# A change to a kernel

A Trainium2 kernel in Tile. Each change is traced through the code before it is run; then its result is given, and at the end why.

## The inputs

From the reference program:

~~~python
D_MODEL = 1024
BATCH = 1
SEQ = 256
DEPTH = 2
GRID_W = 64
CTX_LEN = 256
N_MIXERS = 3
EPS = 1e-6
ROPE_BASE = 10000.0
Q_BLOCK = 128
N_MOD = 6
MLA_HEADS = 8
MLA_NOPE = 128
MLA_ROPE = 64
MLA_V = 128
MLA_Q_RANK = 384
MLA_KV_RANK = 256
HG_HEADS = 8
HG_DK = D_MODEL // HG_HEADS
HG_DV = D_MODEL // HG_HEADS
HG_CHUNK = 64
DF_HEADS = 8
DF_DQK = D_MODEL // (2 * DF_HEADS)
DF_DV = 2 * DF_DQK
D_FF = -(-(8 * D_MODEL) // (3 * 256)) * 256
N_MLA = (DEPTH + N_MIXERS - 1) // N_MIXERS
N_HG = (DEPTH + N_MIXERS - 2) // N_MIXERS
N_DF = DEPTH // N_MIXERS
A_HEADS = 8
A_KV_HEADS = 2
A_GROUP = A_HEADS // A_KV_HEADS
A_HEAD_DIM = 64
A_WIDTH = A_HEADS * A_HEAD_DIM
A_KV_WIDTH = A_KV_HEADS * A_HEAD_DIM
A_SCALE = A_HEAD_DIM ** -0.5
ROPE_THETA = 10000.0
ROPE_FREQS = A_HEAD_DIM // 4
B_GROUPS = 4
B_WIDTH = D_MODEL // 2
B_GROUP_DIM = B_WIDTH // B_GROUPS
POOL_WINDOWS = (2, 4, 8, 16)
EVEN_IN = A_WIDTH + 2 * A_KV_WIDTH + B_WIDTH
EVEN_OUT = A_WIDTH + B_WIDTH
C_HEADS = 16
def setup_inputs(seed=0):
    out = dict(first_inputs(seed))
    for name, value in second_inputs(seed + 1).items():
        if name != "x":
            out[name + "_2"] = value
    return out
def setup_inputs(seed=0):
    import zlib
    import numpy as np
    out = dict(_drawn_inputs(seed))
    spreads = {}
    factors = {'norm1_w': 4.713,
     'norm2_w': 5.658,
     'mla_q_norm_w': 8.0,
     'mla_kv_norm_w': 8.0,
     'mla_qn_w': 8.0,
     'mla_qr_w': 8.0,
     'mla_kn_w': 8.0,
     'mla_kr_w': 8.0,
     'hg_o_norm_w': 25.567,
     'a_q_gain_2': 64.0,
     'a_k_gain_2': 63.711,
     'na_rel_bias_2': 27.593,
     'moe_b_group_2': 64.0,
     'moe_b_expert_2': 58.384,
     'ctx_2': 4.573,
     'c_ctx_2': 5.497,
     'ada_b_2': 8.0,
     'norm_mix_g_2': 6.349,
     'norm_ffn_g_2': 8.0,
     'pool_w_2': 4.028,
     'pool_scale_2': 8.0,
     'odd_w_in_2': 3.927,
     'odd_w_out_2': 3.906,
     'moe_w_group_2': 6.681,
     'moe_w_expert_2': 6.608,
     'moe_w1_2': 6.276,
     'moe_w3_2': 5.834,
     'moe_w2_2': 5.814}
    for name, (base, spread) in spreads.items():
        noise = np.random.default_rng([zlib.crc32(name.encode()), seed]).standard_normal(out[name].shape)
        drawn = base * np.exp(spread * noise) if base else spread * noise
        out[name] = jnp.asarray(drawn.astype(out[name].dtype))
    for name, factor in factors.items():
        out[name] = (out[name] * factor).astype(out[name].dtype)
    return out
~~~

## The kernel

This version passes the check below. Parts that the changes do not touch are left out, as marked.

~~~python
import math
from contextlib import ExitStack, contextmanager
import numpy as np
import concourse.bass as bass
import concourse.tile as tile
from concourse import mybir
F32 = mybir.dt.float32
F32R = mybir.dt.float32r
I32 = mybir.dt.int32
AF = mybir.ActivationFunctionType
ALU = mybir.AluOpType
AX = mybir.AxisListType
PSUM = bass.MemoryType.PSUM
P = 128
D = 1024
NC = 8
T = 512
S = 256
# ... lines 19 to 31 left out
        return np.ascontiguousarray(np.concatenate(self.parts, axis=1))
# ... lines 33 to 42 left out
def consts():
# ... lines 44 to 68 left out
    ang = np.concatenate([ar, ar, ac, ac], -1).T
    ang = np.concatenate([ang, ang], 0)
# ... lines 71 to 84 stand in the diff
    c.add("e32", np.tile(np.arange(32, dtype=f), (P, 1)))
    c.add("d32", np.tile(32 - np.arange(32, dtype=f), (P, 1)))
# ... lines 87 to 102 left out
def pack(w, mc):
    k, m = w.shape
    kc = k // P
    return np.ascontiguousarray(
        w.reshape(kc, P, m // (P * mc), mc * P).transpose(2, 1, 0, 3).reshape(m // (P * mc), P, kc * mc * P)
    )
# ... lines 109 to 141 left out
def layout(i):
# ... lines 143 to 151 left out
    a["x1"] = np.ascontiguousarray(np.concatenate([feat(i["ctx"][0]), feat(i["x"][0])], 2))
    a["ctx2"] = np.ascontiguousarray(feat(i["ctx_2"][0]))
# ... lines 154 to 160 stand in the diff
    a["mla_uk"] = pack(np.ascontiguousarray(w[:, :, :128]).reshape(256, 1024), 8)
    a["mla_uv"] = pack(np.ascontiguousarray(w[:, :, 128:]).reshape(256, 1024), 8)
    a["mla_o"] = pack(i["mla_w_o"][0], 2)
# ... lines 164 to 198 left out
class Net:
    def __init__(self, tc, I, out, cat, sat, ctx, stages=99, tap=None):
        self.tc, self.nc, self.I, self.out = tc, tc.nc, I, out
# ... lines 202 to 205 left out
        self.cpool = pool("cpool", 1)
        self.sm = pool("sm", 16)
# ... lines 208 to 214 stand in the diff
    def dense(self, name):
        tc = self.tc
        with tc.tile_pool(name=f"ck{name}", bufs=self.CK) as self.ck:
            with tc.tile_pool(name=f"w{name}", bufs=2) as self.wpool:
                yield
# ... lines 220 to 227 left out
    def c(self, name):
        o, n = self.cat[name]
        return self.cst[:, o : o + n]
    def s(self, name):
        o, n = self.sat[name]
        return self.sml[:, o : o + n]
    def chunk(self, dt=F32, shape=(P, 512), name="ck"):
        return self.ck.tile(list(shape), dt, tag="ck", name=name)
# ... lines 236 to 238 left out
    def ps(self, name="ps"):
        return self.psum.tile([P, 512], F32, tag="ps", name=name)
    def raw(self, key, pool=None):
        if key in self.ready:
# ... lines 243 to 251 left out
    def split_w(self, key):
        r = self.raw(key)
# ... lines 254 to 256 left out
        self.nc.scalar.copy(h, r)
        self.nc.vector.tensor_tensor(l, r, h.bitcast(F32), op=ALU.subtract)
        return h, l
    def tick(self, n=1):
        for _ in range(n):
# ... lines 262 to 270 stand in the diff
        self.nc.scalar.copy(h[:, :n], src)
        (eng or self.nc.vector).tensor_tensor(l[:, :n], src, h[:, :n].bitcast(F32), op=ALU.subtract)
        return h, l
    def mm3(self, out, w, a, start, stop):
        mm = self.nc.tensor.matmul
        mm(out, w[0], a[0], start=start, stop=False)
        mm(out, w[0], a[1], start=False, stop=False)
        mm(out, w[1], a[0], start=False, stop=stop)
    def linear(self, keys, kc, mc, acts, sl, consume, first=0):
        n = sl.stop - sl.start
        for u, key in enumerate(keys):
            h, l = self.split_w(key)
            hv = h.rearrange("p (k m) -> p k m", k=kc)
            lv = l.rearrange("p (k m) -> p k m", k=kc)
            for m in range(mc):
                ps = self.ps()
                ms = slice(m * P, (m + 1) * P)
                for k in range(kc):
                    self.mm3(
                        ps[:, :n],
                        (hv[:, k, ms], lv[:, k, ms]),
                        (acts[k][0][:, sl], acts[k][1][:, sl]),
                        k == 0,
# ... lines 294 to 301 stand in the diff
        r = self.chunk(name="r")[:rows, :n]
        q = self.chunk(name="q")[:rows, :n]
# ... lines 304 to 310 left out
    def full_rstd(self, chunks, n):
        nc = self.nc
        s1 = self.ps("s1")
        for k, x in enumerate(chunks):
            sq = self.chunk(name="sq")
            nc.scalar.activation(sq[:, :n], x, AF.Square)
            j = k % 4
            nc.tensor.matmul(s1[32 * j : 32 * j + 32, :n], self.c("ones")[:, :32], sq[:, :n], start=k < 4, stop=k >= 4)
        e = self.chunk(name="s1s")
        nc.scalar.copy(e[:, :n], s1[:, :n])
        nt = n // P
        s2 = self.ps("s2")
        for t in range(nt):
            nc.tensor.matmul(
# ... lines 325 to 330 stand in the diff
                s3[:, t * P : (t + 1) * P],
                y[:, t : t + 1].broadcast_to([P, P]),
                self.c("ident"),
                start=True,
                stop=True,
# ... lines 336 to 341 stand in the diff
        st = self.sm.tile([P, 3, 32], F32, tag="rq", name="rq", bufs=2)
        v, y, q = (st[:, i, :n] for i in range(3))
        V.tensor_scalar(v, src, ninv, EPS, op0=ALU.mult, op1=ALU.add)
# ... lines 345 to 353 left out
    def modulated(self, mod, normw, m_shift, m_scale, segs, sl, keep=False):
        nc = self.nc
        n = sl.stop - sl.start
        A = self.sm.tile([P, 16], F32, tag="modA", name="modA", bufs=2)
# ... lines 358 to 368 left out
        for k in range(NC):
# ... lines 370 to 381 left out
            out.append(t if keep else self.split(t[:, :n], n, eng))
        return out
    def gated_add(self, k, ps, mod, m, segs, sl):
        for cs, row in segs:
            x = self.X[:, k, sl.start + cs.start : sl.start + cs.stop]
            self.nc.vector.scalar_tensor_tensor(
                x, ps[:, cs], self.m(mod, m, row)[:, k : k + 1], x, op0=ALU.mult, op1=ALU.add
            )
# ... lines 390 to 395 stand in the diff
        nc.sync.dma_start(self.sml[:], I["smalls"])
        nc.sync.dma_start(self.cst[:], I["consts"])
        nc.sync.dma_start(self.X[:], I["x1"])
        self.selr = self.cpool.tile([P, 4, P], F32R, name="selr")
        nc.scalar.copy(self.selr[:], self.raw(("sel",)).rearrange("p (a b) -> p a b", a=4))
# ... lines 401 to 410 left out
    def ada(self, blk, l, bias, banks=range(3)):
        nc = self.nc
        name = "ada1" if blk == 0 else "ada2"
# ... lines 414 to 419 stand in the diff
                for j in range(4):
                    nc.tensor.matmul(
                        ps[32 * j : 32 * j + 32, :],
                        self.cs[:, blk, k, :],
# ... lines 424 to 430 left out
            nc.scalar.copy(e[:], ps[:])
            tp = self.ps("adat")
            for b in range(4):
                nc.tensor.transpose(tp[:, b * P : (b + 1) * P], e[:, b * P : (b + 1) * P], self.c("ident"))
            tv = tp[:].rearrange("p (b j r) -> p r j b", b=4, j=4)
            for row in range(2):
                nc.vector.tensor_tensor(
                    mod[:, row].rearrange("p (j b) -> p j b", j=4),
                    tv[:, row],
# ... lines 440 to 445 stand in the diff
        self.nc.scalar.activation(sq[:, :n], src, AF.Square)
        return sq[:, :n]
    def sum_row(self, ps, j, r, sq, start, stop, half=False, n=512):
        w = self.c("halfcol" if half else "onecol")[:, 31 - r : 63 - r]
        self.nc.tensor.matmul(ps[32 * j : 32 * j + 32, :n], w, sq, start=start, stop=stop)
    def spread(self, R, j, r, n=512):
        ps = self.ps("spread")
        w = self.selr[32 * j : 32 * j + 32, r, :]
        self.nc.tensor.matmul(ps[:, :n], w, R[0][32 * j : 32 * j + 32, :n], start=True, stop=False)
        self.nc.tensor.matmul(ps[:, :n], w, R[1][32 * j : 32 * j + 32, :n], start=False, stop=True)
        return ps
    def rows_rstd(self, ps, col, rows=P, n=512):
        r = self.rstd(ps[:rows, :n], self.c("ninv")[:rows, col : col + 1], rows, n)
        h = self.chunk(F32R, name="rh")
        l = self.chunk(F32R, name="rl")
        self.nc.scalar.copy(h[:rows, :n], r)
        self.nc.vector.tensor_tensor(l[:rows, :n], r, h[:rows, :n].bitcast(F32), op=ALU.subtract)
        return h, l
    def rope(self, t):
        nc = self.nc
        x = t[:, S:T]
        ps = self.ps("rot")
        nc.tensor.matmul(ps[:, :S], self.c("rot"), x, start=True, stop=True)
        y = self.chunk(name="ry")
        nc.vector.tensor_tensor(y[:, :S], ps[:, :S], self.c("sin"), op=ALU.mult)
        nc.vector.tensor_tensor(x, x, self.c("cos"), op=ALU.mult)
        nc.vector.tensor_tensor(x, x, y[:, :S], op=ALU.add)
    def softmax(self, ps, nk, scale):
        nc = self.nc
        st = self.small(4)
# ... lines 476 to 483 left out
    def turned(self, p, nk):
        nc = self.nc
        tp = self.ps("tp")
        for kc in range(nk // P):
            nc.tensor.transpose(tp[:, kc * P : (kc + 1) * P], p[:, kc * P : (kc + 1) * P], self.c("ident"))
# ... lines 489 to 491 left out
    def attend(self, units):
        held = []
        def finish(stage):
            for u in held:
                if u[0] == stage:
# ... lines 497 to 499 left out
                    else:
                        u[1][3](u[2])
                        held.remove(u)
                    return
        for i, u in enumerate(units):
            ps = u[0]()
            held.append([0, u, self.softmax(ps, u[1], u[2])])
            if i >= self.AHEAD:
# ... lines 508 to 513 stand in the diff
            finish(1)
# ... lines 515 to 580 stand in the diff
                        cur["o"] = self.ps("o")
                    o = cur["o"]
                    for kc in range(nk // P):
                        nc.tensor.matmul(
                            o[:, qc * P : (qc + 1) * P],
                            V[kc][h // 4][:, (h % 4) * P : (h % 4 + 1) * P],
                            pt[:, kc * P : (kc + 1) * P],
                            start=kc == 0,
                            stop=kc == nk // P - 1,
# ... lines 590 to 597 left out
    def token_major(self, key, kc, acts, nh, width, tcs=range(4)):
        h, l = self.split_w(key)
        hv = h.rearrange("p (k m) -> p k m", k=kc)
        lv = l.rearrange("p (k m) -> p k m", k=kc)
        per = 512 // width
        out, at = [], 0
        for t in tcs:
            ts = slice(t * P, (t + 1) * P)
            row = []
            for n in range(nh):
                ns = slice(n * width, (n + 1) * width)
                if at % per == 0:
                    ps, e = self.ps(), self.chunk(name="tm")
                o = slice(at % per * width, (at % per + 1) * width)
                for k in range(kc):
                    self.mm3(
                        ps[:, o],
                        (acts[k][0][:, ts], acts[k][1][:, ts]),
                        (hv[:, k, ns], lv[:, k, ns]),
                        k == 0,
                        k == kc - 1,
                    )
                row.append(e[:, o])
# ... lines 621 to 626 stand in the diff
        nc, I = self.nc, self.I
        n = sl.stop - sl.start
        for g, (h0, nh) in enumerate(HID):
            U, held = [], []
            def take(k, ps):
# ... lines 632 to 634 left out
                p1 = held.pop()
# ... lines 636 to 653 left out
    def lower_bounds(self, pool):
# ... lines 655 to 663 left out
        nc.vector.reciprocal(sm, sm)
# ... lines 665 to 670 stand in the diff
    def hgrn_(self, a, mod, hpool):
        nc, I = self.nc, self.I
        lb, om = self.lower_bounds(hpool)
        mk = hpool.tile([P, 8, P], mybir.dt.uint8, name="mk")
        nc.vector.tensor_copy(mk[:], self.raw(("masks",)).rearrange("p (a b) -> p a b", a=8))
        zero = hpool.tile([P, 1], F32, name="zero")
        nc.vector.memset(zero[:], 0.0)
        lat = slice(S, T)
        O, G = [], []
        sums = self.psum.tile([P, 512], F32, tag="ps", name="osum")
        for hp in range(4):
# ... lines 682 to 684 left out
            fc, kc, fl, kl = ([self.chunk(name=nm) for _ in range(2)] for nm in ("fc", "kc", "fl", "kl"))
# ... lines 686 to 690 left out
            def take_z(d):
                def take(k, ps):
                    i = d * 8 + hp * 2 + k
                    o_, l_ = om[:, i : i + 1], lb[:, i : i + 1]
                    ks = slice(k * S, (k + 1) * S)
                    ft, kt = self.chunk(name="f"), self.chunk(name="k")
                    nc.scalar.activation(ft[:], ps[:], AF.Sigmoid)
                    nc.scalar.activation(kt[:], ps[:], AF.Sigmoid, scale=-1.0)
                    nc.vector.tensor_scalar(fl[d][:, ks], ft[:, S:], o_, l_, op0=ALU.mult, op1=ALU.add)
                    nc.vector.tensor_scalar(kl[d][:, ks], kt[:, S:], o_, None, op0=ALU.mult)
                    nc.vector.tensor_scalar(fc[d][:, ks], ft[:, :S], o_, l_, op0=ALU.mult, op1=ALU.add)
                    nc.vector.tensor_scalar(kc[d][:, ks], kt[:, :S], o_, None, op0=ALU.mult)
                return take
            self.linear([("hg_in", base + 1)], 8, 2, a, slice(0, T), take_z(0))
            self.linear([("hg_in", base + 2)], 8, 2, a, slice(0, T), take_z(1))
            self.linear([("hg_in", base)], 8, 2, a, lat, take_q)
# ... lines 707 to 814 stand in the diff
            rb = self.spread(R, hp, 0)
            ot = O[hp]
            nc.vector.scalar_tensor_tensor(ot[:], ot[:], self.s("on"), rb[:], op0=ALU.mult, op1=ALU.mult)
            nc.gpsimd.tensor_tensor(ot[:], ot[:], G[hp][:], op=ALU.mult)
            h, lo = self.split(ot[:])
            for k in range(2):
                ks = slice(k * S, (k + 1) * S)
                A.append((h[:, ks], lo[:, ks]))
# ... lines 823 to 831 left out
    def even(self, a, mod, segs, sl):
        nc, I = self.nc, self.I
        cnt = [self.chunk(name="cnt") for _ in range(2)]
        for i in range(2):
            nc.sync.dma_start(cnt[i][:], I["cnts"][:, i * 512 : (i + 1) * 512])
        Q, K, U, V = [], [], [], []
        sums, tok = self.ps("sums"), self.ps("tok")
        def take(k, ps):
            t = self.chunk(name="eq")
            if k < 4:
# ... lines 842 to 872 stand in the diff
        A = [None] * 8
        pw = self.split_w(("pool_w", 0))
        for g, w in enumerate((2, 4, 8, 16)):
            m = self.chunk(name="mean")
            for q in range(2):
# ... lines 878 to 880 left out
                step, n = 1, 272
                while step < w:
                    n -= step
                    nc.gpsimd.tensor_tensor(nxt[:, :n], cur[:, :n], cur[:, step : step + n], op=ALU.add)
                    cur, nxt = nxt, cur
                    step *= 2
                c1 = cnt[g // 2][:, (g % 2) * S : (g % 2 + 1) * S]
# ... lines 888 to 900 stand in the diff
        units, cur = [], {}
        for c in range(4):
            for qc in range(4):
                for kv in range(2):
                    nk = S if qc < 2 else T
                    hs = slice(64 * kv, 64 * kv + 64)
                    def scores(c=c, hs=hs, qs=slice(qc * P, (qc + 1) * P), nk=nk):
                        ps = self.ps("sc")
                        nc.tensor.matmul(ps[:, :nk], Q[c][hs, qs], K[0][hs, :nk], start=True, stop=True)
                        return ps
                    def apply(pt, c=c, qc=qc, kv=kv, hs=hs, nk=nk):
# ... lines 912 to 914 left out
                        for kc in range(nk // P):
                            nc.tensor.matmul(
                                o[hs, qc * P : (qc + 1) * P],
                                V[0][:, kc * P + 64 * kv : kc * P + 64 * kv + 64],
                                pt[:, kc * P : (kc + 1) * P],
                                start=kc == 0,
                                stop=kc == nk // P - 1,
                            )
                        if qc == 3 and kv == 1:
# ... lines 924 to 929 stand in the diff
    def odd(self, a, mod):
        nc, I = self.nc, self.I
        lat = slice(S, T)
        Q, K, V = [], [], []
        def take_q(k, ps):
            if k % 2 == 0:
                Q.append(self.chunk(name="oq"))
            nc.scalar.mul(Q[-1][:, (k % 2) * S : (k % 2 + 1) * S], ps[:, :S], 0.125)
# ... lines 938 to 945 left out
        A = []
        units, cur = [], {}
        for c in range(8):
            for qc in range(2):
                for hh in range(2):
                    hs = slice(64 * hh, 64 * hh + 64)
                    def scores(c=c, qc=qc, hh=hh, hs=hs):
                        if qc == 0:
                            b = cur[c, hh] = self.chunk(name="bias")
                            nc.sync.dma_start(b[:], I["bias"][c, :, hh * 512 : (hh + 1) * 512])
                        ps = self.ps("sc")
                        qs = slice((c % 2) * S + qc * P, (c % 2) * S + (qc + 1) * P)
                        nc.tensor.matmul(ps[:], Q[c // 2][hs, qs], K[c][hs, :], start=True, stop=True)
                        nc.vector.tensor_tensor(
                            ps[:, S:T], ps[:, S:T], cur[c, hh][:, qc * S : (qc + 1) * S], op=ALU.add
                        )
                        return ps
# ... lines 963 to 995 left out
    def moe(self, l, kept, mod, segs, sl, after):
        nc, I, tc = self.nc, self.I, self.tc
        n = sl.stop - sl.start
        TC = n // P
        G = 2 if n == T else 4
# ... lines 1001 to 1005 left out
        ps = self.ps("lg")
# ... lines 1007 to 1010 left out
        tp = self.ps("lgt")
        for t in range(TC):
            nc.tensor.transpose(tp[:, t * 36 : (t + 1) * 36], lg[:36, t * P : (t + 1) * P], self.c("ident")[:36, :36])
# ... lines 1014 to 1020 left out
        V, ACT = nc.vector, nc.scalar
        bc = lambda t, m: t.unsqueeze(2).broadcast_to([P, TC, m])
# ... lines 1023 to 1065 left out
            nc.tensor.matmul(pp[:, 256:288], self.c("ones"), both[:, u], start=u == 0, stop=u == TC - 1)
# ... lines 1067 to 1092 left out
                    nc.tensor.transpose(tp[:, c * P : (c + 1) * P], kept[k][:, t * P : (t + 1) * P], self.c("ident"))
# ... lines 1094 to 1138 left out
                k = self.sm.tile([P, 8], F32, tag="ks", name="ks", bufs=4)
# ... lines 1140 to 1190 left out
                nc.tensor.transpose(tp[:, c * P : (c + 1) * P], u[:, c * P : (c + 1) * P], self.c("ident"))
# ... lines 1192 to 1236 left out
        kt, kr = keys(0.0)
        nxt = [0]
        total = self.RING + self.ring2.bufs
        first = len([k for k in order if k in self.ready])
        def static(g):
            def get(nm, x, half):
                i = nxt[0]
                key = (f"moe_{nm}", l, g * G + x, half)
# ... lines 1245 to 1266 left out
        with tc.For_i(0, r, 1):
            kt, kr = keys(lo_t[:])
# ... lines 1269 to 1283 left out
    def run(self):
        nc, tc, I = self.nc, self.tc, self.I
# ... lines 1286 to 1289 left out
        with self.dense("a"):
# ... lines 1291 to 1295 left out
            self.background += [
# ... lines 1297 to 1301 left out
            self.pace = 1
            self.mla(a, m0, whole, al)
# ... lines 1304 to 1318 stand in the diff
                return
            a = self.modulated(m1, "norm2_1", 3, 4, latent, lat)
            self.ffn(1, a, m1, latent, lat)
# ... lines 1322 to 1332 stand in the diff
            self.moe(0, h, n0, whole, al, [("od_in", 4 + u) for u in range(4)] + [("od_in", u) for u in range(2)])
            self.tap("x_moe0", self.X[:])
        if self.stages < 7:
            return
        with self.dense("b"):
            a = self.modulated(n1, "nmix_1", 0, 1, whole, al)
            self.odd(a, n1)
            self.tap("x_odd", self.X[:])
# ... lines 1341 to 1354 left out
def kernel(**inputs):
# ... lines 1356 to 1359 left out
    I = {
# ... lines 1361 to 1369 left out
~~~

## The check

Each version is built for the chip and then run in the instruction-level simulator with its race detector on. The run must end, and the outputs must be finite and agree with the reference within bounds. A version can fail by a data race, a semaphore race, a deadlock, NaN or inf, wrong values, a read of memory that it has not written, or a refusal by the build. The simulator fills memory that was never written with NaN and refuses most reads of bytes that still belong to an earlier tile. Tile gives a tile its slot at its first write; tiles of one tag take their slots in the order in which the code first writes them, while other ready work may be reordered; a deadlock over slots is found when the kernel is built.

## Change 1, to the kernel above

~~~diff
--- before.py
+++ after.py
@@ -71,14 +71,14 @@
     c.add("cos", np.cos(ang).astype(f))
     c.add("sin", np.sin(ang).astype(f))
     c.add("tri", np.triu(np.ones((P, P), f), 1))
-    n = np.ones((P, 4), f)
-    n[:, 0] = 1.0
-    n[0:32, 0], n[32:64, 0], n[64:96, 0] = 1 / 384, 1 / 256, 1 / 128
-    n[:, 1] = 1 / 128
+    n = np.ones((P, 5), f)
+    n[:, 0] = 1 / 256
+    n[:32, 1], n[32:, 1] = 1 / 384, 1 / 128
+    n[:, 2] = 1 / 128
     for j in range(4):
-        n[32 * j + 2 : 32 * j + 4, 1] = 1 / 64
-    n[:, 2] = 1 / 64
+        n[32 * j + 2 : 32 * j + 4, 2] = 1 / 64
     n[:, 3] = 1 / 128
+    n[:, 4] = 1 / 64
     c.add("ninv", n)
     c.add("iota", np.tile(np.arange(256, dtype=f), (P, 1)))
     c.add("slot", (np.arange(16)[None] * P + np.arange(P)[:, None]).astype(f))
@@ -154,7 +154,7 @@
     a["ada1"] = np.ascontiguousarray(i["ada_w"])
     a["ada2"] = np.ascontiguousarray(i["ada_w_2"])
     w = i["mla_w_in"][0]
-    a["mla_in"] = pack(np.concatenate([w, w[:, 640:704]], 1), 2)
+    a["mla_in"] = pack(np.concatenate([w[:, 384:704], w[:, 640:704], w[:, :384]], 1), 2)
     w = i["mla_w_uq"][0].reshape(384, 8, 192)
     a["mla_uq"] = pack(np.concatenate([w[:, :, :128].reshape(384, 1024), w[:, :, 128:].reshape(384, 512)], 1), 4)
     w = i["mla_w_ukv"][0].reshape(256, 8, 256)
@@ -208,7 +208,7 @@
         self.ring = pool("ring", self.RING)
         self.psum = pool("psum", 8, space=PSUM)
         self.ring2 = None
-        self.ready, self.background = {}, []
+        self.ready, self.background, self.side, self.due = {}, [], [], []
         self.load_consts()
     RING = 6
     @contextmanager
@@ -262,9 +262,27 @@
             if self.background:
                 if next(self.background[0], self) is self:
                     self.background.pop(0)
-    def drain(self, name=None):
-        while self.background:
+    def need(self, key, bank):
+        while len(self.mods[key]) <= bank or self.half_done[key]:
             self.tick()
+    def later(self, n, fn):
+        self.due.append([n, fn])
+    def step(self):
+        for d in self.due:
+            d[0] -= 1
+        for d in [d for d in self.due if d[0] <= 0]:
+            self.due.remove(d)
+            d[1]()
+        if self.side and next(self.side[0], self) is self:
+            self.side.pop(0)
+    def flush(self):
+        while self.due:
+            self.due.pop(0)[1]()
+    def finish_side(self, ticks=0):
+        while self.side:
+            if next(self.side[0], self) is self:
+                self.side.pop(0)
+            self.tick(ticks)
     def split(self, src, n=512, eng=None):
         h = self.chunk(F32R, name="h")
         l = self.chunk(F32R, name="l")
@@ -294,8 +312,9 @@
                         k == kc - 1,
                     )
                 consume(first + u * mc + m, ps)
+                self.step()
             self.tick(self.pace)
-    pace = 0
+    pace = fill = 0
     def rstd(self, src, ninv, rows=P, n=512):
         nc = self.nc
         v = self.chunk(name="v")[:rows, :n]
@@ -325,6 +344,7 @@
                 s2[:, t : t + 1], e[:, t * P : (t + 1) * P], self.c("ones4")[:, 0:1], start=True, stop=True
             )
         y = self.rsqrt(s2[:, :nt], 1.0 / D, nt)
+        self.tick(self.fill)
         s3 = self.ps("s3")
         for t in range(nt):
             nc.tensor.matmul(
@@ -336,6 +356,7 @@
             )
         r = self.chunk(name="rs")
         nc.scalar.copy(r[:, :n], s3[:, :n])
+        self.tick(self.fill)
         return r[:, :n]
     def rsqrt(self, src, ninv, n):
         V = self.nc.vector
@@ -390,6 +411,7 @@
     def load_consts(self):
         nc, I = self.nc, self.I
         self.mods = {(b, l): [] for b in range(2) for l in range(2)}
+        self.half_done = {k: False for k in self.mods}
         self.cst = self.cpool.tile(list(I["consts"].shape), F32, name="cst")
         self.sml = self.cpool.tile(list(I["smalls"].shape), F32, name="sml")
         self.X = self.cpool.tile([P, NC, T], F32, name="X")
@@ -414,6 +436,7 @@
         for n in banks:
             mod = self.cpool.tile([P, 2, 16], F32, name=f"mod{blk}{l}{n}")
             self.mods[blk, l].append(mod)
+            self.half_done[blk, l] = True
             ps = self.ps("ada")
             for k in range(NC):
                 r = self.raw((name, l, slice(k * P, (k + 1) * P), slice(n * 2048, (n + 1) * 2048)))
@@ -440,6 +463,7 @@
                     self.s(bias)[:, n * 16 : (n + 1) * 16].rearrange("p (j b) -> p j b", j=4),
                     op=ALU.add,
                 )
+            self.half_done[blk, l] = False
             yield
     def square(self, src, n=512):
         sq = self.chunk(name="sq")
@@ -508,6 +532,7 @@
                 finish(0)
             if i >= self.AHEAD + 1:
                 finish(1)
+            self.step()
             self.tick(self.pace)
         while held:
             finish(0)
@@ -515,66 +540,88 @@
     AHEAD = 3
     def mla(self, a, mod, segs, sl):
         nc, I = self.nc, self.I
-        raws, sums = [], self.ps("sums")
-        place = [(0, True, False), (0, False, False), (0, False, True), (1, True, False), (1, False, True), (2, True, True)]
+        scaled = lambda t, w, rb: nc.vector.scalar_tensor_tensor(t[:], t[:], w, rb[:], op0=ALU.mult, op1=ALU.mult)
+        raws, ckv, cq = {}, [], []
+        s_kv, s_q = self.ps("skv"), self.ps("sq")
         def take(k, ps):
-            t = self.chunk(name="cq")
+            t = raws[k] = self.chunk(name="cq")
             nc.scalar.copy(t[:], ps[:])
-            raws.append(t)
-            j, st, sp = place[k]
-            self.sum_row(sums, j, 0, self.square(ps[:]), st, sp)
+            sq = self.square(ps[:])
+            if k < 2:
+                self.later(1, lambda: self.sum_row(s_kv, 0, 0, sq, k == 0, k == 1))
+            elif k == 2:
+                self.later(1, lambda: self.sum_row(s_q, 1, 0, sq, True, True))
+            else:
+                self.later(1, lambda: self.sum_row(s_q, 0, 0, sq, k == 3, k == 5))
+            if k == 2:
+                R = self.rows_rstd(s_kv, 0, 32)
+                def go():
+                    rb = self.spread(R, 0, 0)
+                    for i in range(2):
+                        scaled(raws[i], self.s("cq")[:, 3 + i : 4 + i], rb)
+                        ckv.append(self.split(raws[i][:]))
+                self.later(2, go)
         self.linear([("mla_in", u) for u in range(3)], 8, 2, a, sl, take)
-        R = self.rows_rstd(sums, 0, 96)
-        cn = []
-        for j, ks in ((0, (0, 1, 2)), (1, (3, 4)), (2, (5,))):
-            rb = self.spread(R, j, 0)
-            for k in ks:
-                w = self.s("cq")[:, k : k + 1] if k < 5 else self.s("kr")
-                nc.vector.scalar_tensor_tensor(raws[k][:], raws[k][:], w, rb[:], op0=ALU.mult, op1=ALU.mult)
-                if k < 5:
-                    cn.append(self.split(raws[k][:]))
-        KR = raws[5]
-        self.rope(KR)
-        KN, sums = [], self.ps("sums")
+        self.flush()
+        RQ = self.rows_rstd(s_q, 1, 64)
+        def cq_go():
+            rb = self.spread(RQ, 0, 0)
+            for i in range(3):
+                scaled(raws[3 + i], self.s("cq")[:, i : i + 1], rb)
+                cq.append(self.split(raws[3 + i][:]))
+        def kr_go():
+            scaled(raws[2], self.s("kr"), self.spread(RQ, 1, 0))
+            self.rope(raws[2])
+        self.later(4, cq_go)
+        self.later(7, kr_go)
+        KR = raws[2]
+        KN, s_k = [], self.ps("sk")
         def take(k, ps):
             t = self.chunk(name="kn")
             nc.scalar.copy(t[:], ps[:])
             KN.append(t)
-            self.sum_row(sums, k % 4, k // 4, self.square(ps[:]), k < 4, k >= 4)
-        self.linear([("mla_uk", 0)], 2, 8, cn[3:], sl, take)
-        RK = self.rows_rstd(sums, 3)
-        Q, sums = [], self.ps("sums")
+            sq = self.square(ps[:])
+            self.later(1, lambda: self.sum_row(s_k, k % 4, k // 4, sq, k < 4, k >= 4))
+        self.linear([("mla_uk", 0)], 2, 8, ckv, sl, take)
+        self.flush()
+        RK = self.rows_rstd(s_k, 3)
+        Q, s_q2 = [], self.ps("sq2")
         def take(k, ps):
             t = self.chunk(name="q")
             nc.scalar.copy(t[:], ps[:])
             Q.append(t)
             sq = self.square(ps[:])
             if k < 8:
-                self.sum_row(sums, k % 4, k // 4, sq, k < 4, False)
+                self.later(1, lambda: self.sum_row(s_q2, k % 4, k // 4, sq, k < 4, False))
             else:
-                self.sum_row(sums, k - 8, 2, sq, False, True, half=True)
-        self.linear([("mla_uq", u) for u in range(3)], 3, 4, cn[:3], sl, take)
-        for k in range(8):
-            rb = self.spread(RK, k % 4, k // 4)
-            nc.vector.scalar_tensor_tensor(KN[k][:], KN[k][:], self.s("kn"), rb[:], op0=ALU.mult, op1=ALU.mult)
-        R = self.rows_rstd(sums, 1)
-        V = self.token_major(("mla_uv", 0), 2, cn[3:], 2, 512)
-        for k in range(12):
-            rb = self.spread(R, k % 4, k // 4) if k < 8 else self.spread(R, k - 8, 3)
-            w = self.s("qn") if k < 8 else self.s("qr")
-            nc.vector.scalar_tensor_tensor(Q[k][:], Q[k][:], w, rb[:], op0=ALU.mult, op1=ALU.mult)
-            if k >= 8:
+                self.later(1, lambda: self.sum_row(s_q2, k - 8, 2, sq, False, True, half=True))
+        self.linear([("mla_uq", u) for u in range(3)], 3, 4, cq, sl, take)
+        self.flush()
+        RN = self.rows_rstd(s_q2, 2)
+        V = self.token_major(("mla_uv", 0), 2, ckv, 2, 512)
+        def prepare(h):
+            if h > 7:
+                return
+            scaled(KN[h], self.s("kn"), self.spread(RK, h % 4, h // 4))
+            scaled(Q[h], self.s("qn"), self.spread(RN, h % 4, h // 4))
+            if h % 2 == 0:
+                k = 8 + h // 2
+                scaled(Q[k], self.s("qr"), self.spread(RN, h // 2, 3))
                 self.rope(Q[k])
+        prepare(0)
+        prepare(1)
         scale = 1.0 / math.sqrt(192)
         O, units, cur = [], [], {}
         for h in range(8):
             for qc in range(4):
                 nk = S if qc < 2 else T
-                def scores(h=h, qs=slice(qc * P, (qc + 1) * P), nk=nk):
+                def scores(h=h, qc=qc, qs=slice(qc * P, (qc + 1) * P), nk=nk):
                     hs = slice(64 * (h % 2), 64 * (h % 2) + 64)
                     ps = self.ps("sc")
                     nc.tensor.matmul(ps[:, :nk], Q[h][:, qs], KN[h][:, :nk], start=True, stop=False)
                     nc.tensor.matmul(ps[:, :nk], Q[8 + h // 2][hs, qs], KR[hs, :nk], start=False, stop=True)
+                    if qc == 0:
+                        prepare(h + 2)
                     return ps
                 def apply(pt, h=h, qc=qc, nk=nk):
                     if qc == 0:
@@ -621,6 +668,7 @@
                 at += 1
                 if at % per == 0:
                     self.nc.scalar.copy(e[:], ps[:])
+                    self.step()
             out.append(row)
         return out
     def ffn(self, l, a, mod, segs, sl):
@@ -665,6 +713,115 @@
         nc.vector.tensor_tensor(lb, e1, sm, op=ALU.mult)
         nc.vector.tensor_scalar(om, lb, -1.0, 1.0, op0=ALU.mult, op1=ALU.add)
         return lb, om
+    def hg_chain(self, hp, q, fc, kc, fl, kl, V, O, sums, mk, zero):
+        nc = self.nc
+        zr = zero[:].broadcast_to([P, S - 1])
+        decs = []
+        for k in range(2):
+            ks = slice(k * S, (k + 1) * S)
+            kf, ff, kb, fb = kc[0][:, ks], fc[0][:, ks], kc[1][:, ks], fc[1][:, ks]
+            dec = self.chunk(name="dec")
+            nc.vector.tensor_tensor_scan(dec[:, S - 2 :: -1], ff[:, S - 1 : 0 : -1], zr, 1.0, op0=ALU.mult, op1=ALU.add)
+            nc.vector.tensor_tensor_scan(dec[:, S + 1 : T], fb[:, 0 : S - 1], zr, 1.0, op0=ALU.mult, op1=ALU.add)
+            nc.gpsimd.tensor_tensor(dec[:, 0 : S - 1], dec[:, 0 : S - 1], kf[:, 0 : S - 1], op=ALU.mult)
+            nc.gpsimd.tensor_copy(dec[:, S - 1 : S], kf[:, S - 1 : S])
+            nc.gpsimd.tensor_tensor(dec[:, S + 1 : T], dec[:, S + 1 : T], kb[:, 1:S], op=ALU.mult)
+            nc.gpsimd.tensor_copy(dec[:, S : S + 1], kb[:, 0:1])
+            decs.append(dec)
+        Tf, Tb = fl
+        Kf, Kb = kl
+        Qf, Qb = self.chunk(name="Qf"), self.chunk(name="Qb")
+        qt, kt = q, self.chunk(name="kt")
+        nc.vector.tensor_tensor(kt[:], Kf[:], Kb[:], op=ALU.add)
+        nc.vector.tensor_tensor(Qf[:], q[:], Tf[:], op=ALU.mult)
+        nc.vector.tensor_tensor(Qb[:], q[:], Tb[:], op=ALU.mult)
+        yield
+        att, far = self.chunk(name="att"), self.chunk(name="far")
+        mul = lambda e, o, i: e.tensor_tensor(o, o, i, op=ALU.mult)
+        for lev in range(9):
+            nqt, nkt = qt, kt
+            if lev < 8:
+                h = 1 << lev
+                blk = lambda t: t[:].rearrange("p (b s h) -> p b s h", s=2, h=h)
+                nqt, nkt = self.chunk(name="qt"), self.chunk(name="kt")
+                nc.scalar.copy(blk(nqt)[:, :, 1], blk(Qf)[:, :, 1])
+                nc.scalar.copy(blk(nqt)[:, :, 0], blk(Qb)[:, :, 0])
+                nc.scalar.copy(blk(nkt)[:, :, 0], blk(Kf)[:, :, 0])
+                nc.scalar.copy(blk(nkt)[:, :, 1], blk(Kb)[:, :, 1])
+                nb = T // (2 * h)
+                tv = lambda t: t[:, : 2 * nb].rearrange("p (b s) -> p b s", s=2)
+                bc = lambda t, side: tv(t)[:, :, side : side + 1].broadcast_to([P, nb, h])
+                mul(nc.vector, blk(Qf)[:, :, 1], bc(Tf, 0))
+                mul(nc.vector, blk(Qb)[:, :, 0], bc(Tb, 1))
+                if lev < 7:
+                    mul(nc.gpsimd, blk(Kf)[:, :, 0], bc(Tf, 1))
+                    mul(nc.vector, blk(Kb)[:, :, 1], bc(Tb, 0))
+                    nf, nb_ = self.chunk(name="Tf"), self.chunk(name="Tb")
+                    nc.vector.tensor_tensor(nf[:, :nb], tv(Tf)[:, :, 0], tv(Tf)[:, :, 1], op=ALU.mult)
+                    nc.vector.tensor_tensor(nb_[:, :nb], tv(Tb)[:, :, 0], tv(Tb)[:, :, 1], op=ALU.mult)
+                    Tf, Tb = nf, nb_
+            ps = self.ps("att")
+            for k in range(2):
+                for t in range(2):
+                    s_ = 1 - t if lev == 8 else t
+                    nc.tensor.matmul(
+                        ps[:, (2 * k + t) * P : (2 * k + t + 1) * P],
+                        kt[:, k * S + s_ * P : k * S + (s_ + 1) * P],
+                        qt[:, k * S + t * P : k * S + (t + 1) * P],
+                        start=True,
+                        stop=True,
+                    )
+            if lev == 0:
+                nc.vector.tensor_copy(att[:], ps[:])
+            elif lev < 8:
+                nc.vector.copy_predicated(
+                    att[:].rearrange("p (a b) -> p a b", a=4),
+                    mk[:, lev, :].unsqueeze(1).broadcast_to([P, 4, P]),
+                    ps[:].rearrange("p (a b) -> p a b", a=4),
+                )
+            else:
+                nc.scalar.copy(far[:], ps[:])
+            qt, kt = nqt, nkt
+            if lev == 0:
+                ktok = []
+                for dec in decs:
+                    tp = self.ps("ktp")
+                    for j in range(4):
+                        nc.tensor.transpose(tp[:, j * P : (j + 1) * P], dec[:, j * P : (j + 1) * P], self.c("ident"))
+                    x = self.chunk(name="ktok")
+                    nc.scalar.copy(x[:], tp[:])
+                    ktok.append(x)
+            elif lev == 1:
+                sp = self.ps("st")
+                for k in range(2):
+                    for d in range(2):
+                        for t in range(2):
+                            nc.tensor.matmul(
+                                sp[:, (2 * k + d) * P : (2 * k + d + 1) * P],
+                                ktok[k][:, (2 * d + t) * P : (2 * d + t + 1) * P],
+                                V[t][0][:, k * P : (k + 1) * P],
+                                start=t == 0,
+                                stop=t == 1,
+                            )
+                states = self.chunk(name="states")
+                nc.scalar.copy(states[:], sp[:])
+            yield
+        o = self.ps("ho")
+        for k in range(2):
+            es = slice(k * P, (k + 1) * P)
+            for t in range(2):
+                os_ = slice((2 * k + t) * P, (2 * k + t + 1) * P)
+                mm = nc.tensor.matmul
+                mm(o[:, os_], V[2 + t][0][:, es], att[:, os_], start=True, stop=False)
+                mm(o[:, os_], states[:, 2 * k * P : (2 * k + 1) * P], Qf[:, os_], start=False, stop=False)
+                mm(o[:, os_], states[:, (2 * k + 1) * P : (2 * k + 2) * P], Qb[:, os_], start=False, stop=False)
+                mm(o[:, os_], V[3 - t][0][:, es], far[:, os_], start=False, stop=True)
+        ot = self.chunk(name="ot")
+        nc.scalar.copy(ot[:], o[:])
+        O.append(ot)
+        sq = self.square(o[:])
+        yield
+        self.sum_row(sums, hp, 0, sq, True, True)
     def hgrn(self, a, mod):
         with self.tc.tile_pool(name="hgp", bufs=1) as hp:
             self.hgrn_(a, mod, hp)
@@ -707,108 +864,9 @@
             V = self.token_major(("hg_in", base + 3), 8, a, 1, 256)
             self.linear([("hg_in", base + 4)], 8, 2, a, lat, take_g)
             G.append(g)
-            states = []
-            for k in range(2):
-                ks = slice(k * S, (k + 1) * S)
-                kf, ff, kb, fb = kc[0][:, ks], fc[0][:, ks], kc[1][:, ks], fc[1][:, ks]
-                dec = self.chunk(name="dec")
-                nc.vector.tensor_tensor_scan(
-                    dec[:, S - 2 :: -1], ff[:, S - 1 : 0 : -1], zero[:].broadcast_to([P, S - 1]), 1.0, op0=ALU.mult, op1=ALU.add
-                )
-                nc.vector.tensor_tensor_scan(
-                    dec[:, S + 1 : T], fb[:, 0 : S - 1], zero[:].broadcast_to([P, S - 1]), 1.0, op0=ALU.mult, op1=ALU.add
-                )
-                nc.gpsimd.tensor_tensor(dec[:, 0 : S - 1], dec[:, 0 : S - 1], kf[:, 0 : S - 1], op=ALU.mult)
-                nc.gpsimd.tensor_copy(dec[:, S - 1 : S], kf[:, S - 1 : S])
-                nc.gpsimd.tensor_tensor(dec[:, S + 1 : T], dec[:, S + 1 : T], kb[:, 1:S], op=ALU.mult)
-                nc.gpsimd.tensor_copy(dec[:, S : S + 1], kb[:, 0:1])
-                tp = self.ps("ktp")
-                for j in range(4):
-                    nc.tensor.transpose(tp[:, j * P : (j + 1) * P], dec[:, j * P : (j + 1) * P], self.c("ident"))
-                kt = self.chunk(name="ktok")
-                nc.scalar.copy(kt[:], tp[:])
-                sp = self.ps("st")
-                for d in range(2):
-                    for t in range(2):
-                        nc.tensor.matmul(
-                            sp[:, d * P : (d + 1) * P],
-                            kt[:, (2 * d + t) * P : (2 * d + t + 1) * P],
-                            V[t][0][:, k * P : (k + 1) * P],
-                            start=t == 0,
-                            stop=t == 1,
-                        )
-                st = self.chunk(name="state")
-                nc.scalar.copy(st[:, :S], sp[:, :S])
-                states.append(st)
-            v3 = lambda t: t[:].rearrange("p (k t) -> p k t", k=2)
-            Tf, Tb = fl
-            Kf, Kb = kl
-            Qf, Qb = self.chunk(name="Qf"), self.chunk(name="Qb")
-            qt, kt = q, self.chunk(name="kt")
-            nc.gpsimd.tensor_tensor(kt[:], Kf[:], Kb[:], op=ALU.add)
-            nc.vector.tensor_tensor(Qf[:], q[:], Tf[:], op=ALU.mult)
-            nc.vector.tensor_tensor(Qb[:], q[:], Tb[:], op=ALU.mult)
-            att = self.chunk(name="att")
-            far = self.chunk(name="far")
-            for lev in range(9):
-                if lev:
-                    h = 1 << (lev - 1)
-                    qt, kt = self.chunk(name="qt"), self.chunk(name="kt")
-                    blk = lambda t: t[:].rearrange("p (b s h) -> p b s h", s=2, h=h)
-                    nc.scalar.copy(blk(qt)[:, :, 1], blk(Qf)[:, :, 1])
-                    nc.scalar.copy(blk(qt)[:, :, 0], blk(Qb)[:, :, 0])
-                    nc.scalar.copy(blk(kt)[:, :, 0], blk(Kf)[:, :, 0])
-                    nc.scalar.copy(blk(kt)[:, :, 1], blk(Kb)[:, :, 1])
-                ps = self.ps("att")
-                for k in range(2):
-                    for t in range(2):
-                        s_ = 1 - t if lev == 8 else t
-                        nc.tensor.matmul(
-                            ps[:, (2 * k + t) * P : (2 * k + t + 1) * P],
-                            kt[:, k * S + s_ * P : k * S + (s_ + 1) * P],
-                            qt[:, k * S + t * P : k * S + (t + 1) * P],
-                            start=True,
-                            stop=True,
-                        )
-                if lev == 0:
-                    nc.vector.tensor_copy(att[:], ps[:])
-                elif lev < 8:
-                    nc.vector.copy_predicated(
-                        att[:].rearrange("p (a b) -> p a b", a=4),
-                        mk[:, lev, :].unsqueeze(1).broadcast_to([P, 4, P]),
-                        ps[:].rearrange("p (a b) -> p a b", a=4),
-                    )
-                else:
-                    nc.scalar.copy(far[:], ps[:])
-                if lev:
-                    nb = T // (2 * h)
-                    tv = lambda t: t[:, : 2 * nb].rearrange("p (b s) -> p b s", s=2)
-                    bc = lambda t, side: tv(t)[:, :, side : side + 1].broadcast_to([P, nb, h])
-                    mul = lambda e, o, i: e.tensor_tensor(o, o, i, op=ALU.mult)
-                    mul(nc.vector, blk(Qf)[:, :, 1], bc(Tf, 0))
-                    mul(nc.vector, blk(Qb)[:, :, 0], bc(Tb, 1))
-                    if lev < 8:
-                        mul(nc.gpsimd, blk(Kf)[:, :, 0], bc(Tf, 1))
-                        mul(nc.gpsimd, blk(Kb)[:, :, 1], bc(Tb, 0))
-                        nf, nb_ = self.chunk(name="Tf"), self.chunk(name="Tb")
-                        nc.vector.tensor_tensor(nf[:, :nb], tv(Tf)[:, :, 0], tv(Tf)[:, :, 1], op=ALU.mult)
-                        nc.vector.tensor_tensor(nb_[:, :nb], tv(Tb)[:, :, 0], tv(Tb)[:, :, 1], op=ALU.mult)
-                        Tf, Tb = nf, nb_
-            o = self.ps("ho")
-            for k in range(2):
-                es = slice(k * P, (k + 1) * P)
-                for t in range(2):
-                    os_ = slice((2 * k + t) * P, (2 * k + t + 1) * P)
-                    mm = nc.tensor.matmul
-                    mm(o[:, os_], V[2 + t][0][:, es], att[:, os_], start=True, stop=False)
-                    mm(o[:, os_], V[3 - t][0][:, es], far[:, os_], start=False, stop=False)
-                    mm(o[:, os_], states[k][:, 0:P], Qf[:, os_], start=False, stop=False)
-                    mm(o[:, os_], states[k][:, P:S], Qb[:, os_], start=False, stop=True)
-            ot = self.chunk(name="ot")
-            nc.scalar.copy(ot[:], o[:])
-            O.append(ot)
-            sq = self.square(o[:])
-            self.sum_row(sums, hp, 0, sq, True, True)
+            self.finish_side()
+            self.side.append(self.hg_chain(hp, q, fc, kc, fl, kl, V, O, sums, mk, zero))
+        self.finish_side(1)
         R = self.rows_rstd(sums, 3)
         A = []
         for hp in range(4):
@@ -842,31 +900,40 @@
                 nc.scalar.activation(t[:], ps[:], AF.Copy, scale=self.s("aq"))
                 Q.append(t)
                 sq = self.square(ps[:])
-                for c in range(4):
-                    nc.tensor.matmul(
-                        tok[:, c * 8 + k * 2 : c * 8 + k * 2 + 2],
-                        sq[:, c * P : (c + 1) * P],
-                        self.c("halfcol")[:, 31:33],
-                        start=True,
-                        stop=True,
-                    )
-                self.rope(t)
+                def go():
+                    for c in range(4):
+                        nc.tensor.matmul(
+                            tok[:, c * 8 + k * 2 : c * 8 + k * 2 + 2],
+                            sq[:, c * P : (c + 1) * P],
+                            self.c("halfcol")[:, 31:33],
+                            start=True,
+                            stop=True,
+                        )
+                    self.rope(t)
+                self.later(1, go)
                 return
             nc.scalar.copy(t[:], ps[:])
             if k == 4:
-                self.sum_row(sums, 0, 0, self.square(ps[:]), True, True, half=True)
-                R = self.rows_rstd(sums, 2, 32)
-                rb = self.spread(R, 0, 2)
-                nc.vector.scalar_tensor_tensor(t[:], t[:], self.s("ak"), rb[:], op0=ALU.mult, op1=ALU.mult)
-                self.rope(t)
+                sq = self.square(ps[:])
                 K.append(t)
+                def norm():
+                    self.sum_row(sums, 0, 0, sq, True, True, half=True)
+                    R = self.rows_rstd(sums, 4, 32)
+                    def go():
+                        rb = self.spread(R, 0, 2)
+                        nc.vector.scalar_tensor_tensor(t[:], t[:], self.s("ak"), rb[:], op0=ALU.mult, op1=ALU.mult)
+                    self.later(2, go)
+                    self.later(3, lambda: self.rope(t))
+                self.later(1, norm)
             elif k == 5:
-                tp = self.ps("vt")
-                for c in range(4):
-                    nc.tensor.transpose(tp[:, c * P : (c + 1) * P], t[:, c * P : (c + 1) * P], self.c("ident"))
-                v = self.chunk(name="ev")
-                nc.scalar.copy(v[:], tp[:])
-                V.append(v)
+                def turn():
+                    tp = self.ps("vt")
+                    for c in range(4):
+                        nc.tensor.transpose(tp[:, c * P : (c + 1) * P], t[:, c * P : (c + 1) * P], self.c("ident"))
+                    v = self.chunk(name="ev")
+                    nc.scalar.copy(v[:], tp[:])
+                    V.append(v)
+                self.later(1, turn)
             else:
                 U.append(t)
         self.linear([("ev_in", u) for u in (2, 3, 4)], 8, 2, a, sl, take, first=4)
@@ -888,13 +955,18 @@
                 nc.vector.tensor_tensor(m[:, q * S : (q + 1) * S], cur[:, 8 - w // 2 : 8 - w // 2 + S], c1, op=ALU.mult)
             nc.vector.tensor_tensor(m[:], m[:], U[g][:], op=ALU.subtract)
             mh = self.split(m[:])
-            ps = self.ps("mix")
-            gs = slice(g * P, (g + 1) * P)
-            self.mm3(ps[:], (pw[0][:, gs], pw[1][:, gs]), (mh[0][:], mh[1][:]), True, True)
-            b = self.chunk(name="b")
-            nc.vector.tensor_scalar(b[:], ps[:], self.s("psc")[:, g : g + 1], None, op0=ALU.mult)
-            A[4 + g] = self.split(b[:])
+            def mix(g=g, mh=mh):
+                ps = self.ps("mix")
+                gs = slice(g * P, (g + 1) * P)
+                self.mm3(ps[:], (pw[0][:, gs], pw[1][:, gs]), (mh[0][:], mh[1][:]), True, True)
+                b = self.chunk(name="b")
+                nc.vector.tensor_scalar(b[:], ps[:], self.s("psc")[:, g : g + 1], None, op0=ALU.mult)
+                A[4 + g] = self.split(b[:])
+            self.later(10 + 4 * g, mix)
         self.linear([("ev_in", u) for u in (0, 1)], 8, 2, a, sl, take)
+        while first := [d for d in self.due if d[1].__name__ != "mix"]:
+            self.due.remove(first[0])
+            first[0][1]()
         rq = self.rsqrt(tok[:, :32], 1.0 / 64, 32)
         scale = self.small(32)
         nc.vector.tensor_scalar(scale, rq, 0.125, None, op0=ALU.mult)
@@ -924,6 +996,7 @@
                             A[c] = self.split(o[:])
                     units.append((scores, nk, scale[:, qc * 8 + c * 2 + kv : qc * 8 + c * 2 + kv + 1], apply))
         self.attend(units)
+        self.flush()
         self.linear(
             [("ev_out", u) for u in range(4)], 8, 2, A, sl, lambda k, ps: self.gated_add(k, ps, mod, 2, segs, sl)
         )
@@ -1304,15 +1377,16 @@
             self.tap("x_mla", self.X[:])
             if self.stages < 2:
                 return
-            self.pace = 2
+            self.fill = 2
             a = self.modulated(m0, "norm2_0", 3, 4, whole, al)
             self.ffn(0, a, m0, whole, al)
             self.tap("x_ffn0", self.X[:])
             if self.stages < 3:
                 return
-            self.drain()
+            self.pace = 0
+            self.need((0, 1), 2)
             a = self.modulated(m1, "norm1_1", 0, 1, whole, al)
-            nc.sync.dma_start(self.X[:, :, 0:S], I["ctx2"])
+            nc.gpsimd.dma_start(self.X[:, :, 0:S], I["ctx2"])
             self.hgrn(a, m1)
             self.tap("x_hg", self.X[:])
             if self.stages < 4:
@@ -1322,11 +1396,14 @@
             self.tap("x_ffn1", self.X[:])
             if self.stages < 5:
                 return
+            self.need((1, 0), 2)
             a = self.modulated(n0, "nmix_0", 0, 1, whole, al)
             self.even(a, n0, whole, al)
             self.tap("x_even", self.X[:])
             if self.stages < 6:
                 return
+            self.need((1, 1), 2)
+            self.fill = 0
             self.fetch(self.expert_keys(0, 2)[: self.RING])
         with self.experts("0", 44, 3):
             h = self.modulated(n0, "nffn_0", 3, 4, whole, al, keep=True)
~~~

### Trace

1. Hunks in order.
- `ninv` grows from 4 to 5 columns.
- `mla_in` columns are permuted.
- `side` and `due` lists are added.
- `drain` gives way to `need`, `later`, `step`, `flush` and `finish_side`.
- `linear`, `attend` and `token_major` call `step`.
- `full_rstd` ticks by `fill`.
- `ada` sets `half_done`.
- `mla` gets delayed sums and `prepare`.
- The hgrn body becomes the generator `hg_chain`, which runs beside the next head pair.
- `even` delays its norms and `mix`.
- `run` changes pace and fill, adds `need`, and moves the `ctx2` load to the gpsimd queue.
- Tags touched: `ck`, `ps`, ring, wpool.

2. `ninv` against its users.
- `rows_rstd(s_kv, 0, 32)` reads 1/256, the KV rank.
- `rows_rstd(s_q, 1, 64)` reads 1/384 in rows 0-31 and 1/128 in rows 32-63. The second is the 64 rope columns held twice, so 128 squares.
- `s_q2` takes column 2, which is the old column 1. `s_k` and hgrn keep column 3. `even` takes column 4, the old column 2.
- No other printed call reads a renumbered column. Lines 938-945 are left out.

3. `mla_in` order. `w[:, 384:704]` gives chunks 0 and 1 for KV and half of chunk 2. `w[:, 640:704]` repeats the rope half. `w[:, :384]` gives chunks 3, 4 and 5. `go` scales `raws[0..1]` by `cq[:, 3+i]`, `cq_go` scales `raws[3..5]` by `cq[:, i]` and `kr_go` scales `raws[2]` by `kr`. The pairing matches.

4. Is `s_kv` complete when `rows_rstd(s_kv, ...)` is traced at k=2? `later(1, ...)` is appended in `consume`. The `self.step()` right after it takes 1 to 0 and fires it.
- k=0 writes with start, k=1 with stop, and both precede the consume of k=2.
- `go`, with count 2, falls to 1 after k=2 and fires after k=3. `ckv` therefore holds two pairs before `mla_uk`.
- `k` and `sq` are locals of each `take` call, so late binding does no harm.

5. `s_q`: k=2 writes partitions 32-63 with start and stop, and k=3..5 write 0-31 starting at k=3. The PSUM page clears bits per bank and quadrant, so neither start disturbs the other. Rows 0-63 are all written before the read of 64 rows.

6. `cq_go` (4) and `kr_go` (7) run inside the eight steps of `mla_uk`. `cq` is full before `mla_uq`. `KR` names `raws[2]`, scaled and roped by step 7. The `s_k` sums fire each step, ahead of `rows_rstd(s_k, 3)`.

7. `prepare`. Heads 0 and 1 are prepared first.
- Head 0 at `qc == 0` prepares head 2 and `Q[9]`.
- Head 5 prepares 7. Heads 6 and 7 return at `h > 7`.
- `Q[8 + h // 2]` is prepared on even h only, so it is never scaled twice.
- `spread(RN, h // 2, 3)` equals the old `k - 8` row. Every tile is scaled before its scores.
- PSUM stays small: one score bank, one spread or rot, `o`, `ada` and a transpose, out of 8.

8. Can `need` spin for ever? It ticks until three banks exist and `half_done` is False. `half_done` turns False after the last bias add, just before the yield. It ends if the background list contains those generators. Lines 1297 to 1301 are left out; the old `drain` emptied that same list before `m1`, `n0` and `n1` were used. `(1, 1)` is finished before `fetch(self.expert_keys...)` fills the six ring slots, so no ada read is queued behind the prefetch.

9. `hg_chain` algebra. New trip `lev` prepares what the old trip `lev + 1` used.
- lev=0: h=1, copies from unmultiplied Qf, Qb, Kf and Kb, then multiplies. The matmul uses `q` and Kf+Kb.
- lev=3: h=8, nb=32. The matmul takes the copies made at lev=2 with h=4, as the old lev=3 did.
- lev=7: h=128, nb=2. Q is multiplied and K is not (`lev < 7`), matching the old `lev < 8`.
- lev=8: matmul only, into `far`.
- Final Qf and Qb carry all eight multiplies.

10. `states` columns `(2k+d)*P` are read as `2*k*P` and `(2*k+1)*P`. In `sp` each 128-column group starts and stops before the next start clears the bank's bits. In `o` four matmuls run per group, closed by `far`. The accumulation is sound.

11. Order across head pairs. `finish_side()` empties the chain of hp-1 before hp's is appended, so `O` stays ordered. `sum_row(sums, hp, ...)` hits quadrant hp, and `finish_side(1)` completes hp=3 before `rows_rstd(sums, 3)`. Moving the Kb multiply and the sum to vector is legal on SBUF operands. The broadcast scan input is unchanged.

12. Does `ck` still suffice? The next pair's linears give ten steps: prologue, then lev 0 to 8. Worst place, hp=3, eighth step, lev=6:
- `a` 16, `G` 3, `O` 2.
- New pair: fc, kc, fl, kl 8, `q` 1, V 2.
- Chain: att, Qf, Qb, Kf, Kb, Tf, Tb, nf, nb, qt, kt, nqt, nkt, V 1, states, which is 15 at most.
- Sum: at most 47 tiles of 2 KiB.
- At step 9: 16+3+2+11+13 plus `g` is 46, plus any temporary.
- Before the change one pair at a time needed about 40.
- `CK` is in a left-out line. Below about 47, a first write could wait on a release coded later, which can be a build deadlock. X 16, ring 48 and wpool 32 KiB, if each weight tile is 8 KiB, leave room near 48 tiles beside the constants. The count is tight and unresolved.

13. `mla` at attend holds `RK` and `RN`, 4 tiles more, reaching about 44 with held softmax tiles. That is below the hgrn peak.

14. `even`.
- K: `norm` fires at step 1, `go` at 3, rope at 4, all within six steps.
- `turn` fires at once, so `V[0]` exists.
- The Q squares reach `tok` before `rsqrt`; the `while first` loop removes any leftovers.
- `mix` counts 10, 14, 18 and 22 pass the four `ev_in` steps and fire in attend steps 6, 10, 14 and 18 of 32. `A[4..7]` are set before `ev_out`.
- `mix` binds `g` and `mh` by default arguments.

15. `pw` stays live over the `split_w` of `ev_in` 0 and 1, with `bufs=2`. Unit 0 takes the second slot. Unit 1 reuses unit 0's slot once its matmuls end, since slots come from a free pool. `pw` is released in attend, before `ev_out` needs both slots.

16. The `ctx2` load on gpsimd is fp32 to fp32 with 128 partitions. Tile orders it after the reads of X in `modulated`. `fill` ticks fall between closed matmul groups.

17. Weighing: arithmetic, ordering and indices close at every printed place. The riskiest new demand is the overlapped hgrn chain on `ck` (step 12), where a deadlock at build is the most likely failure if `CK` is under about 47. No printed line shows that. The riskiest new access, the read of `s_kv` at k=2, is closed by `self.step()` after `consume`. The forecast is a pass, with slot deadlock as the rival.

Verdict before the run: it passes the check (chance of passing: 64 in 100).

### Result

The version passed the check.

## Why change 1 passed

A near version read memory that it had not written, or went out of bounds:

~~~text
RuntimeError: Attempt to read data for psum tensor tok_9880 (id: 428) accessed memory that's potentially conflicting with
  - ps_10190 (line 240, 
~~~

From that version to this one:

~~~diff
--- before.py
+++ after.py
@@ -271,6 +271,7 @@
         for d in self.due:
             d[0] -= 1
-        while self.due and self.due[0][0] <= 0:
-            self.due.pop(0)[1]()
+        for d in [d for d in self.due if d[0] <= 0]:
+            self.due.remove(d)
+            d[1]()
         if self.side and next(self.side[0], self) is self:
             self.side.pop(0)
@@ -964,6 +965,7 @@
             self.later(10 + 4 * g, mix)
         self.linear([("ev_in", u) for u in (0, 1)], 8, 2, a, sl, take)
-        while not self.due[0][1].__name__ == "mix":
-            self.due.pop(0)[1]()
+        while first := [d for d in self.due if d[1].__name__ != "mix"]:
+            self.due.remove(first[0])
+            first[0][1]()
         rq = self.rsqrt(tok[:, :32], 1.0 / 64, 32)
         scale = self.small(32)
@@ -995,4 +997,5 @@
                     units.append((scores, nk, scale[:, qc * 8 + c * 2 + kv : qc * 8 + c * 2 + kv + 1], apply))
         self.attend(units)
+        self.flush()
         self.linear(
             [("ev_out", u) for u in range(4)], 8, 2, A, sl, lambda k, ps: self.gated_add(k, ps, mod, 2, segs, sl)
~~~

The place most exposed is the read `self.rsqrt(tok[:, :32], ...)` in `even`. Its only writers are the `go` closures that `take` queues with `self.later(1, go)`. The four `mix` entries (10, 14, 18, 22) are queued before the `ev_in` 0 and 1 linear, so they stand ahead of every `go`.

In the near version `step` looked only at `self.due[0]`. Four steps took the first `mix` from 10 to 6, so no `go` behind it fired. The drain loop then ended at once, because the head was named `mix`. The read of `tok` was issued with none of its matmuls issued. The message says just that: a read of `tok_9880` in bytes that conflict with a `ps` tile. That the bank held the bytes of another `ps` tile, by its higher number made after `tok`, is likely.

Here `for d in [d for d in self.due if d[0] <= 0]` fires each `go` in the step after its own consume, wherever it stands. All four pieces of `tok` are therefore written, and each Q is roped, before `rsqrt`. With that line the later loop `while first := [...]` finds nothing left; it guards the same read.

The deciding rule comes from the code and the message: a delayed writer must be issued before its reader, since Tile orders only the accesses it has been given.

On a chip. No chip run of this version is shown, and a pass in the simulator leaves that open.

The trace in hindsight. Step 14 decided it, since it puts the Q writes before `rsqrt`; but it never says that the `mix` entries stand in front of them, nor quotes the comprehension in `step`, which step 4 uses only implicitly. Recounted: attend steps 6, 10, 14 and 18 of 32, ten side steps, at most 47 tiles at the eighth and 46 at the ninth all hold. Steps 7, 12, 13 and 15 rest partly on left-out lines (softmax, `CK`, the weight tags), and step 8 on the left-out background list. The pass settles that the slots suffice at build and that `need` ends.

To carry over. When work is deferred through a counted list, check whether an entry with a long count can stand in front of a short one, and trace each deferred write to its first reader under that firing rule.
